# A change to a kernel

A Trainium2 kernel in raw Bass. Each change is traced through the code before it is run; then its result is given, and at the end why.

## The inputs

From the reference program:

~~~python
D_MODEL = 1024
BATCH = 1
SEQ = 512
DEPTH = 1
DEC_BATCH = 1
DEC_SEQ = 2048
PAST_LEN = 128
N_MEM = 256
BRANCH_W = 512
N_BRANCH = 3
EPS = 1e-6
GLA_HEADS = 4
GLA_DK = 64
GLA_DV = 128
GLA_RANK = 16
GLA_TAU = 16.0
GLA_CHUNK = 64
GLA_Q = GLA_HEADS * GLA_DK
GLA_V = GLA_HEADS * GLA_DV
DIFF_HEADS = 4
DIFF_HD = 64
DIFF_DV = 2 * DIFF_HD
DIFF_QK = DIFF_HEADS * 2 * DIFF_HD
DIFF_V = DIFF_HEADS * DIFF_DV
Q_BLOCK = 128
CROSS_HEADS = 4
CROSS_HD = 128
CROSS_Q = CROSS_HEADS * CROSS_HD
SPLITS = (GLA_Q, GLA_Q, GLA_V, 2 * GLA_RANK, BRANCH_W,
          DIFF_QK, DIFF_QK, DIFF_V, BRANCH_W,
          CROSS_Q, BRANCH_W, N_BRANCH * D_MODEL)
IN_COLS = GLA_Q * 2 + GLA_V + 2 * GLA_RANK + BRANCH_W + DIFF_QK * 2 + DIFF_V + BRANCH_W + CROSS_Q + BRANCH_W + N_BRANCH * D_MODEL
kernel_name = "hybrid_gla_diffattn_memxattn_encoder"
_drawn_inputs = setup_inputs
def setup_inputs(seed: int = 0) -> dict:
    key = jax.random.key(seed)
    ks = jax.random.split(key, 17)
    f32 = jnp.float32
    nrm = lambda k, s: jax.random.normal(k, s, f32)
    return {
        "x_prompt": nrm(ks[0], (BATCH, SEQ, D_MODEL)),
        "x_sample": nrm(ks[1], (DEC_BATCH, DEC_SEQ, D_MODEL)),
        "mem_prompt": nrm(ks[2], (BATCH, N_MEM, D_MODEL)),
        "mem_sample": nrm(ks[3], (DEC_BATCH, N_MEM, D_MODEL)),
        "norm_g": 1.0 + 0.02 * nrm(ks[4], (DEPTH, D_MODEL)),
        "w_in": nrm(ks[5], (DEPTH, D_MODEL, IN_COLS)) * D_MODEL ** -0.5,
        "gla_gate_w2": nrm(ks[6], (DEPTH, 2, GLA_RANK, GLA_Q)) * GLA_RANK ** -0.5,
        "gla_gate_b": 0.1 * nrm(ks[7], (DEPTH, 2, GLA_Q)),
        "gla_norm_g": 1.0 + 0.02 * nrm(ks[8], (DEPTH, GLA_DV)),
        "diff_lambda": 0.1 * nrm(ks[9], (DEPTH, 4, DIFF_HD)),
        "diff_norm_g": 1.0 + 0.02 * nrm(ks[10], (DEPTH, DIFF_DV)),
        "mem_norm_g": 1.0 + 0.02 * nrm(ks[11], (DEPTH, D_MODEL)),
        "w_mem_kv": nrm(ks[12], (DEPTH, D_MODEL, 2 * CROSS_Q)) * D_MODEL ** -0.5,
        "w_branch": nrm(ks[13], (DEPTH, N_BRANCH, BRANCH_W, D_MODEL)) * BRANCH_W ** -0.5,
        "w_out": nrm(ks[14], (DEPTH, D_MODEL, D_MODEL)) * D_MODEL ** -0.5,
        "final_norm_g": 1.0 + 0.02 * nrm(ks[15], (D_MODEL,)),
    }
def setup_inputs(seed=0):
    import zlib
    import numpy as np
    out = dict(_drawn_inputs(seed))
    spreads = {}
    factors = {'norm_g': 3.57,
     'gla_gate_b': 4.502,
     'gla_norm_g': 8.0,
     'diff_lambda': 8.0,
     'diff_norm_g': 8.0,
     'mem_norm_g': 8.0,
     'final_norm_g': 2.859}
    for name, (base, spread) in spreads.items():
        noise = np.random.default_rng([zlib.crc32(name.encode()), seed]).standard_normal(out[name].shape)
        drawn = base * np.exp(spread * noise) if base else spread * noise
        out[name] = __import__('jax').numpy.asarray(drawn.astype(out[name].dtype))
    for name, factor in factors.items():
        out[name] = (out[name] * factor).astype(out[name].dtype)
    return out
~~~

## The kernel

This version passes the check below. Parts that the changes do not touch are left out, as marked.

~~~python
import concourse.bass as bass
from concourse import mybir
from contextlib import ExitStack
import numpy as np
FP32 = mybir.dt.float32
FP32R = mybir.dt.float32r
I32 = mybir.dt.int32
ALU = mybir.AluOpType
ACT = mybir.ActivationFunctionType
AXX = mybir.AxisListType.X
P = 128
D = 1024
KT = D // P
SEQS = (512, 2048)
TOK = sum(SEQS)
# ... lines 16 to 18 left out
CH = 512
EPS = 1e-6
LAMBDA_INIT = 0.2
H = 4
GK = 64
GV = 128
RANK = 16
TAU = 16.0
W = 512
N_FEAT = 16
GQ_BLOCK, GK_BLOCK, DQ_BLOCK, DK_BLOCK, CQ_BLOCK = 0, 2, 4, 8, 12
SLOPES = [2.0 ** (-8.0 * (h + 1) / H) for h in range(H)]
# ... lines 31 to 37 left out
    def sb(self, name, shape, dtype=FP32):
        return self.ctx.enter_context(self.nc.sbuf_tensor(f"{self.phase}_{name}", shape, dtype))
    def ps(self, name, shape):
        return self.ctx.enter_context(self.nc.psum_tensor(f"{self.phase}_{name}", shape, FP32))
    def sem(self, name):
        s = self.nc.alloc_semaphore(f"{self.phase}_{name}")
        self.allocated.append(s)
        return s
# ... lines 46 to 57 left out
class Chain:
    def __init__(self, engine, semaphore, base=0):
        self.engine, self.semaphore, self.base, self.n = engine, semaphore, base, 0
    def __call__(self, instruction):
        self.n += 1
        instruction.then_inc(self.semaphore, 1)
        self.engine.wait_ge(self.semaphore, self.base + self.n)
# ... lines 65 to 76 left out
def phase_norm(nc, x_all, gains, ident_dram, hT_hi, hT_lo):
    with ExitStack() as ctx:
        m = Mem(nc, ctx, "norm")
        B = 2
# ... lines 81 to 85 left out
        stat = m.sb("stat", [P, B, 4])
# ... lines 87 to 89 left out
        consts_in = m.sem("consts_in")
# ... lines 91 to 94 left out
        hi_ready = m.sem("hi_ready")
        lo_ready = m.sem("lo_ready")
# ... lines 97 to 102 left out
        PER = RSQRT_STEPS + 1
# ... lines 104 to 131 left out
        def _(dve):
            dve.wait_ge(consts_in, 32)
            for g, (i0, i1) in enumerate(((0, n_x), (n_x, n))):
                with dve.Fori(i0, i1) as i:
                    for b in range(B):
                        step = Chain(dve, steps, i * (B * PER) + b * PER)
# ... lines 138 to 160 left out
def phase_project(nc, name, hT_hi, hT_lo, first_token, n_chunks, w_stream, n_stream, w_narrow, w_values, featT, narrowT, values):
    with ExitStack() as ctx:
        m = Mem(nc, ctx, name)
        NV, NN = len(w_values), len(w_narrow)
        SLOTS, BANKS, TT, COLS = 2, 4, CH // P, W // P
# ... lines 166 to 183 left out
        def resident_piece(u):
# ... lines 185 to 187 left out
            cols = slice(c * P, (c + 1) * P)
# ... lines 189 to 195 left out
        def _(sp):
# ... lines 197 to 200 left out
            with sp.Fori(0, n_chunks) as c:
                sp.wait_ge(unit_done, c * per)
                for k in range(KT):
                    cols = bass.ds(c * CH + first_token, CH)
# ... lines 205 to 290 left out
def phase_decay(nc, narrowT, w2, L_hi, L_lo):
    with ExitStack() as ctx:
# ... lines 293 to 306 left out
        hi_ready = m.sem("hi_ready")
        lo_ready = m.sem("lo_ready")
# ... lines 309 to 335 left out
        def _(act):
            act.preload_act_table_set("natural_log_exp_and_others")
            with act.Fori(0, n) as i:
                for b in range(B):
                    step = Chain(act, act_steps, i * (3 * B) + 3 * b)
# ... lines 341 to 380 left out
def phase_gla_forward(nc, featT, L_hi_dram, L_lo_dram, v_dram, sums_dram, picked_dram, diag_dram, ident_dram,
                      o_dram, qb_dram, kb_dram, decb_dram):
    with ExitStack() as ctx:
        m = Mem(nc, ctx, "glaf")
        S, PAIRS, NL = 2, H // 2, len(LEVELS)
        GROUP = 3
# ... lines 387 to 406 left out
        t_ps, d_ps = td_ps[:, 0], td_ps[:, 1]
        consts_in = m.sem("consts_in")
# ... lines 409 to 417 left out
        turned = m.sem("turned")
# ... lines 419 to 446 left out
        def _(pe):
            pe.wait_ge(consts_in, 64)
            pe.wait_ge(sums_ready, 1)
            def tile(j, i, b, group):
                pe.wait_ge(L_in[b], i * 32 + 32)
                for d in range(2):
                    for a in range(PAIRS):
                        pe.wait_ge(x_ready, j * Z + (d * PAIRS + a))
                        for g in range(N_TYPES // GROUP):
                            cols = slice(g * GROUP * P, (g + 1) * GROUP * P)
# ... lines 457 to 487 left out
                for h in range(H):
                    r = slice(GK * (h % 2), GK * (h % 2 + 1))
                    cols = slice(h // 2 * GV, (h // 2 + 1) * GV)
# ... lines 491 to 504 left out
        def _(act):
            act.preload_act_table(ACT.Exp)
            with act.Fori(0, TOK // P // S) as i:
                for b in range(S):
                    j = i * S + b
                    for d in range(2):
                        for a in range(PAIRS):
# ... lines 512 to 517 left out
                            act.activation(X[:, d, a].rearrange("p (g t) x -> p g (t x)", g=3), z_ps[:, :, 0:GROUP * P], ACT.Exp,
                                           scale=1.0 / TAU).then_inc(x_ready, 1)
# ... lines 520 to 543 left out
        def _(dve):
            dve.wait_ge(consts_in, 64)
            dve.tensor_copy(sums[:, :, :], sums_raw[:, :, :]).then_inc(sums_ready, 1)
            for group, (j0, j1) in enumerate(TILES):
# ... lines 548 to 552 left out
                with dve.Fori(j0 // S, j1 // S) as i:
                    for b in range(S):
# ... lines 555 to 557 left out
                        for d in range(2):
# ... lines 559 to 567 left out
                            if d == 0:
                                dve.wait_ge(pairs_done, j * PG + 1)
                                dve.tensor_tensor(att[:, :, :, :], att_ps[:, :, 0:PAIRS].rearrange("p z l a t -> p z l (a t)"),
                                                  diag[:, :].unsqueeze(1).unsqueeze(1).broadcast_to([P, 2, PAIRS, P]), ALU.mult).then_inc(picked_done, 1)
                            for n in range(NL):
                                dve.wait_ge(picked_done, j * PK + (1 + d * NL + n))
                                dve.wait_ge(pairs_done, j * PG + (1 + d * NGR + n // LG + 1))
                                dve.sem_inc(picks_started, 1)
# ... lines 576 to 585 left out
def phase_gla_backward(nc, v_dram, o_dram, qb_dram, kb_dram, decb_dram, gain_dram, ident_dram, oT):
    with ExitStack() as ctx:
        m = Mem(nc, ctx, "glab")
        S, PAIRS = 2, H // 2
# ... lines 590 to 599 left out
        stat = m.sb("stat", [P, 4, H])
# ... lines 601 to 604 left out
        t_ps = m.ps("t_ps", [P, S, H, P])
        consts_in = m.sem("consts_in")
# ... lines 607 to 614 left out
        turned = m.sem("turned")
# ... lines 616 to 618 left out
        STEPS = 4 + RSQRT_STEPS
# ... lines 620 to 627 left out
        def _(sp):
            sp.dma_start(gain[:, :], gain_dram).then_inc(consts_in, 16)
            sp.dma_start(ident[:, :], ident_dram).then_inc(consts_in, 16)
            def load(n, i, b, group, t0):
                sp.wait_ge(normed, i * S)
                sp.wait_ge(state_ready, i * S)
                sp.sem_inc(loads_started, 1)
# ... lines 635 to 642 left out
        def _(pe):
            pe.wait_ge(consts_in, 32)
            def tile(n, i, b, group, t0):
# ... lines 646 to 661 left out
                done.then_inc(turned, 1)
            groups(pe, tile)
        @block.vector
        def _(dve):
            dve.wait_ge(consts_in, 32)
            dve.tensor_scalar(gain[:, :], gain[:, :], GK ** -0.5, None, ALU.mult).then_inc(steps, 1)
            def tile(n, i, b, group, t0):
# ... lines 669 to 674 left out
                step = Chain(dve, steps, n * STEPS + 1)
# ... lines 676 to 682 left out
                dve.wait_ge(turned, i * S)
# ... lines 684 to 696 left out
        def _(act):
            act.preload_act_table(ACT.Exp)
            def tile(n, i, b, group, t0):
                act.wait_ge(turned, n + 1)
                act.wait_ge(stored[b], i * 16)
                act.activation(out[:, b].rearrange("p h t -> p (h t)"), t_ps[:, b].rearrange("p h t -> p (h t)"), ACT.Copy).then_inc(copied, 1)
# ... lines 703 to 707 left out
def phase_diff(nc, name, featT, v_dram, first, T, alibi_dram, slopes_dram, lambda_dram, ident_dram, o_dram):
    with ExitStack() as ctx:
        m = Mem(nc, ctx, name)
        S, HD, G, LAG = 2, 64, 4, 5
        nq, half = T // P, min(T, 1024)
        halves, KU = T // half, T // P // G
        SH = 2 * halves
        HB = 2 * G // nq if nq < 2 * G else 1
        U, BODIES = HB * nq, H // HB
        k_raw = m.sb("k_raw", [P, 2, T])
        k_hi, k_lo = (m.sb(f"k_{s}", [P, 2, T], FP32R) for s in ("hi", "lo"))
        v_raw = m.sb("v_raw", [P, nq, P])
# ... lines 720 to 739 stand in the diff
        t_ps = m.ps("t_ps", [P, 2, G * P])
        oT_ps = m.ps("oT_ps", [P, G * P])
        o_ps = m.ps("o_ps", [P, G, P])
        consts_in = m.sem("consts_in")
        cleared = m.sem("cleared")
# ... lines 745 to 763 stand in the diff
        turn_used = m.sem("turn_used")
        outT_ready = m.sem("outT_ready")
        inverse_taken = m.sem("inverse_taken")
        turned_back = m.sem("turned_back")
# ... lines 768 to 783 stand in the diff
                self.splits_v = (u - LAG) % nq == 0
                self.v_splits = c * HB + 1 + sum(s <= u for s in split_units)
                self.v_head = c * HB + (u - LAG) // nq
                self.s = self.n * KU
                self.e = self.n * SH
        def turns(engine, body):
            with engine.Fori(0, BODIES) as c:
                for u in range(U):
                    body(Unit(c, u), True)
            for u in range(LAG):
                body(Unit(BODIES, u), False)
        def slot(u, c):
            return (u.u * KU + c) % 2
        def one(ap, i):
            return ap[:, bass.ds(i, 1), :].rearrange("p o c -> p (o c)")
        def keys(b):
            return b // halves, slice(b % halves * half, (b % halves + 1) * half)
        @block.sync
        def _(sp):
            for dst, src in ((table[:, :], alibi_dram[:, ALIBI_MID - (T - P):ALIBI_MID + T]), (slopes[:, :, :], slopes_dram),
                             (lam_in[:, :, :, :], lambda_dram), (ident[:, :], ident_dram)):
                sp.dma_start(dst, src).then_inc(consts_in, 16)
            def load_v(h):
                if h:
                    sp.wait_ge(v_ready, h + (1 if nq > LAG else 2))
                sp.dma_start(v_raw[:, :, :], v_dram[first:first + T, h * P:(h + 1) * P].rearrange("(n p) v -> p n v", p=P)).then_inc(v_in, 16)
            for h in range(H):
                if h:
                    sp.wait_ge(k_ready, h * SH)
                src = featT[DK_BLOCK + h, :, first:first + T].rearrange("(i d) t -> d i t", i=2)
                for r in (slice(0, HD), slice(HD, P)):
                    sp.dma_start(k_raw[r], src).then_inc(k_in, 16)
                if h == 0 or nq > LAG:
# ... lines 817 to 861 stand in the diff
            pe.sem_inc(scores_done, SCORES0)
            pe.sem_inc(turned, TURNED0)
            pe.sem_inc(turn_used, USED0)
            pe.wait_ge(consts_in, 64)
            pe.wait_ge(cleared, 3)
            pe.matmul(oT_ps[:, :], ident[:, :], a[:, 0, 0, 0:G * P], start=True, stop=False)
            def scores(u, b):
                i, cols = keys(b)
                if b == 0:
                    pe.wait_ge(q_ready, u.n + (1 + Q0))
                if u.tile == 0:
                    pe.wait_ge(k_ready, u.h * SH + (b + 1))
                pe.wait_ge(biased, u.e + (b - 1 + BIASED0))
                for c in range(half // 512):
                    for n, part in enumerate((k_hi, k_lo)):
                        done = pe.matmul(s_ps[:, b % 2, c * 512:(c + 1) * 512], q[:, u.slot, i],
                                         part[:, i, cols.start + c * 512:cols.start + (c + 1) * 512], start=n == 0, stop=n == 1)
                done.then_inc(scores_done, 1)
# ... lines 880 to 885 stand in the diff
                    done = pe.transpose(t_ps[:, slot(u, c), j * P:(j + 1) * P], a[:, u.group, j, kt * P:(kt + 1) * P], ident[:, :])
                done.then_inc(turned, 1)
            def values(u, c):
                if c == 0:
                    pe.wait_ge(v_ready, u.v_splits)
                    if u.starts_out:
                        pe.wait_ge(outT_ready, u.out + 1)
                pe.wait_ge(lo_ready, u.s + (c + 1 + LO0))
                kt, s = u.quarter * KU + c, slot(u, c)
                product3(pe, oT_ps[:, :], v_hi[:, kt], v_lo[:, kt], aT_hi[:, s], aT_lo[:, s], kt == 0, kt == nq - 1).then_inc(turn_used, 1)
            def turn_back(u):
                pe.wait_ge(outT_ready, u.out + 1)
                pe.wait_ge(scaled, u.out)
                for j in range(G):
                    done = pe.transpose(o_ps[:, j], outT[:, j * P:(j + 1) * P], ident[:, :])
                done.then_inc(turned_back, 1)
            def turn(u, has_scores):
# ... lines 903 to 910 stand in the diff
                if u.starts_out:
                    turn_back(u)
                for c in range(KU):
                    values(u, c)
                    if c + 2 < KU:
                        transposes(u, c + 2)
                        score(c + 2)
            turns(pe, turn)
            turn_back(Unit(BODIES, LAG))
        @block.scalar
        def _(act):
            act.preload_act_table(ACT.Exp)
            act.wait_ge(lam_steps, 2)
            act.activation(lam[:, 2:4], lam[:, 0:2], ACT.Exp).then_inc(lam_exp, 1)
# ... lines 925 to 943 stand in the diff
                act.activation(outT[:, :], oT_ps[:, :], ACT.Copy).then_inc(outT_ready, 1)
                act.wait_ge(scaled, u.out)
                act.activation(inverse_out[:, :], inverse[:, u.out_slot, :, 0], ACT.Copy).then_inc(inverse_taken, 1)
            def scale_output(u):
                act.wait_ge(turned_back, u.out + 1)
                act.wait_ge(inverse_taken, u.out + 1)
                act.wait_ge(stored[u.out_slot], u.out_turn * 16)
                for j in range(G):
                    done = act.activation(o[:, u.out_slot, j], o_ps[:, j], ACT.Identity, scale=inverse_out[:, j:j + 1])
                done.then_inc(scaled, 1)
                act.wait_ge(scaled, u.out + 1)
                act.dma_start(o_dram[bass.ds(u.out * (G * P), G * P), :].rearrange("(j p) v -> p j v", p=P), o[:, u.out_slot]).then_inc(stored[u.out_slot], 16)
            def turn(u, has_scores):
# ... lines 957 to 964 stand in the diff
                if u.splits_v:
                    act.wait_ge(v_in, u.v_head * 16 + 16)
                    act.wait_ge(turn_used, u.s + USED0)
# ... lines 968 to 985 stand in the diff
            scale_output(last)
            n_out = BODIES * (U // G) + 2
            for b in range(2):
                act.wait_ge(stored[b], n_out // 2 * 16)
# ... lines 990 to 999 stand in the diff
            step = Chain(dve, lam_steps)
            step(dve.tensor_tensor(lam_products[:, :, :], lam_in[:, :, 0], lam_in[:, :, 1], ALU.mult))
            step(dve.tensor_reduce(lam[:, 0:2], lam_products[:, :, :], AXX, ALU.add))
            dve.wait_ge(lam_exp, 1)
            step(dve.tensor_tensor(lam[:, 4:5], lam[:, 3:4], lam[:, 2:3], ALU.subtract))
            step(dve.tensor_scalar(lam[:, 5:6], lam[:, 4:5], 1.0, -LAMBDA_INIT, ALU.mult, ALU.add))
            dve.wait_ge(v_hi_ready, 1)
            dve.tensor_tensor(v_lo[:, :, :], v_raw[:, :, :], v_hi[:, :, :], ALU.subtract).then_inc(v_ready, 1)
            def bias_max(u, b):
# ... lines 1009 to 1015 stand in the diff
                dve.sem_inc(dve_passed, 1)
                at = MAX + 2 * i + f
                dve.tensor_tensor_reduce(out=p[:, u.slot, i, cols], in0=s_ps[:, b % 2, 0:half], in1=table[:, start + cols.start:start + cols.stop],
                                         scale=1.0, scalar=stat[:, u.slot, at - 1:at] if f else -3.0e38, op0=ALU.add, op1=ALU.max,
                                         accum_out=stat[:, u.slot, at:at + 1]).then_inc(biased, 1)
# ... lines 1021 to 1040 stand in the diff
                        i, cols = keys(b)
                        dve.wait_ge(k_hi_ready, u.h * SH + (b + 1))
                        dve.tensor_tensor(k_lo[:, i, cols], k_raw[:, i, cols], k_hi[:, i, cols], ALU.subtract).then_inc(k_ready, 1)
                if u.splits_v:
                    dve.wait_ge(v_hi_ready, u.v_splits)
                    dve.tensor_tensor(v_lo[:, :, :], v_raw[:, :, :], v_hi[:, :, :], ALU.subtract).then_inc(v_ready, 1)
# ... lines 1047 to 1056 stand in the diff
        m = Mem(nc, ctx, "cross")
        S, HD = 2, P
        MT = N_MEM // P
        SCALE = HD ** -0.5
        kT = m.sb("kT", [P, 2, H, N_MEM])
        v = m.sb("v", [P, 2, MT, H * HD])
        q = m.sb("q", [P, S, H, P])
        p = m.sb("p", [P, S, H, N_MEM])
        pT = m.sb("pT", [P, S, MT, H, P])
        o = m.sb("o", [P, S, H, HD])
        ident = m.sb("ident", [P, P])
        stat = m.sb("stat", [P, S, 4, H])
        MAX, NEG_MAX, SUM, RSUM = range(4)
        s_ps = m.ps("s_ps", [P, H, N_MEM])
        t_ps = m.ps("t_ps", [P, 2, 2, 512])
        o_ps = m.ps("o_ps", [P, S, H, HD])
        consts_in = m.sem("consts_in")
        q_in = m.sems("q_in", S)
        scores_done = m.sem("scores_done")
        stat_steps = m.sem("stat_steps")
        max_ready = m.sem("max_ready")
        p_ready = m.sem("p_ready")
        sums_inverted = m.sem("sums_inverted")
        turned = m.sem("turned")
# ... lines 1081 to 1092 left out
        def _(sp):
            sp.dma_start(ident[:, :], ident_dram).then_inc(consts_in, 16)
            for g in range(2):
                rows_of = slice(g * N_MEM, (g + 1) * N_MEM)
                sp.dma_start(kT[:, g], kT_dram[:, :, rows_of].rearrange("h p s -> p h s")).then_inc(consts_in, 16)
                sp.dma_start(v[:, g], v_dram[rows_of, :].rearrange("(n p) v -> p n v", p=P)).then_inc(consts_in, 16)
            def load(n, i, b, g):
                sp.wait_ge(scores_done, i * S)
                sp.dma_start(q[:, b], featT[CQ_BLOCK:CQ_BLOCK + H, :, bass.ds(n * P, P)].rearrange("h p t -> p h t")).then_inc(q_in[b], 16)
            tiles(sp, load)
        @block.tensor
        def _(pe):
            pe.wait_ge(consts_in, 16 * 5)
            def tile(n, i, b, g):
                pe.wait_ge(q_in[b], i * 16 + 16)
                pe.wait_ge(p_ready, n)
                for h in range(H):
                    done = pe.matmul(s_ps[:, h], q[:, b, h], kT[:, g, h], start=True, stop=True)
                done.then_inc(scores_done, 1)
                pe.wait_ge(p_ready, n + 1)
                pe.wait_ge(pT_ready, i * (2 * S))
                for k in range(MT):
                    for h in range(H):
                        done = pe.transpose(t_ps[:, b, k, h * P:(h + 1) * P], p[:, b, h, k * P:(k + 1) * P], ident[:, :])
                    done.then_inc(turned, 1)
# ... lines 1118 to 1125 left out
        def _(act):
            act.preload_act_table(ACT.Exp)
            def tile(n, i, b, g):
                act.wait_ge(max_ready, n + 1)
                act.wait_ge(turned, i * (2 * S))
                for h in range(H):
                    done = act.activation(p[:, b, h], s_ps[:, h], ACT.Exp, bias=stat[:, b, NEG_MAX, h:h + 1], scale=SCALE,
                                          accum_out=stat[:, b, SUM, h:h + 1])
                done.then_inc(p_ready, 1)
# ... lines 1135 to 1146 left out
        def _(dve):
            def tile(n, i, b, g):
                dve.wait_ge(scores_done, n + 1)
                dve.wait_ge(scaled, i * S)
                dve.tensor_reduce(stat[:, b, MAX], s_ps[:, :, :], AXX, ALU.max).then_inc(stat_steps, 1)
                dve.wait_ge(stat_steps, n + 1)
                dve.tensor_scalar(stat[:, b, NEG_MAX], stat[:, b, MAX], -SCALE, None, ALU.mult).then_inc(max_ready, 1)
                dve.wait_ge(p_ready, n + 1)
                dve.reciprocal(stat[:, b, RSUM], stat[:, b, SUM]).then_inc(sums_inverted, 1)
                dve.wait_ge(pv_done, i * S)
                for k in range(MT):
                    dve.wait_ge(turned, n * 2 + (k + 1))
                    dve.tensor_copy(pT[:, b, k].rearrange("p h t -> p (h t)"), t_ps[:, b, k]).then_inc(pT_ready, 1)
            tiles(dve, tile)
def phase_heads(nc, diff_o, cross_o, gains_dram, ident_dram, oT):
    with ExitStack() as ctx:
        m = Mem(nc, ctx, "heads")
        S, NO = 2, 2
# ... lines 1165 to 1168 left out
        stat = m.sb("stat", [P, 4, H])
        out = m.sb("out", [P, S, NO, H * P])
        t_ps = m.ps("t_ps", [P, S, NO, H * P])
        consts_in = m.sem("consts_in")
# ... lines 1173 to 1175 left out
        turned = m.sem("turned")
# ... lines 1177 to 1180 left out
        STEPS = 3 + RSQRT_STEPS
        @block.sync
        def _(sp):
            sp.dma_start(gain[:, :], gains_dram).then_inc(consts_in, 16)
            sp.dma_start(ident[:, :], ident_dram).then_inc(consts_in, 16)
            for g, (t0, t1) in enumerate(((0, SEQS[0]), (SEQS[0], TOK))):
                heads = diff_o[g][2 * CH:, :].rearrange("(h t) v -> t h v", h=H)
                with sp.Fori(0, (t1 - t0) // P // S) as i:
                    for b in range(S):
                        sp.wait_ge(turned, i * S + t0 // P)
# ... lines 1191 to 1193 left out
        def _(dve):
            dve.wait_ge(consts_in, 32)
            dve.tensor_scalar(gain[:, :], gain[:, :], 1.0 - LAMBDA_INIT, None, ALU.mult).then_inc(steps, 1)
            with dve.Fori(0, n_i) as i:
                for b in range(S):
                    dve.wait_ge(o_in[b], i * (16 * NO) + 16 * NO)
                    dve.wait_ge(normed, i * S + b)
                    step = Chain(dve, steps, (i * S + b) * STEPS + 1)
# ... lines 1202 to 1235 left out
def phase_merge(nc, x_all, hT_hi, hT_lo, oT, w_z, w_gb, w_o, final_gain, ident_dram, y):
    with ExitStack() as ctx:
        m = Mem(nc, ctx, "merge")
        S, NZ, NG, NO, NB, WT = 2, 12, 24, KT, 3, W // P
        UNITS, COMB, TT, NC = NZ + NG + NO, NZ + NG, CH // P, TOK // CH
# ... lines 1241 to 1255 left out
        stat = m.sb("stat", [P, 4, TT])
# ... lines 1257 to 1259 left out
        consts_in = m.sem("consts_in")
# ... lines 1261 to 1269 left out
        combined = m.sem("combined")
        steps = m.sem("steps")
        out_copied = m.sem("out_copied")
        turned = m.sem("turned")
# ... lines 1274 to 1278 left out
        Z_STEPS, G_STEPS, T_STEPS = 3, 4, RSQRT_STEPS + 1
        STEPS = NZ * Z_STEPS + NO * G_STEPS + T_STEPS
# ... lines 1281 to 1335 left out
        def _(act):
# ... lines 1337 to 1345 left out
            def chunk(c, last):
# ... lines 1347 to 1372 left out
                for t in range(TT):
                    act.wait_ge(added, c * TT + (t + 1))
                    act.wait_ge(squared, c * TT + t)
                    act.activation(sq[:, :], x[:, t], ACT.Square, accum_out=stat[:, 0, t:t + 1]).then_inc(squared, 1)
# ... lines 1377 to 1380 left out
        def _(pool):
            def low(c, n, s, kt):
                pool.wait_ge(hi_split, c * UNITS + n + 1)
                pool.tensor_tensor(w_lo[:, s, 0:kt], raw[:, s, 0:kt], w_hi[:, s, 0:kt], ALU.subtract).then_inc(lo_split, 1)
# ... lines 1385 to 1390 left out
        def _(pe):
            def z_unit(c, n, s, first):
                if first:
                    pe.wait_ge(out_copied, c * NO)
                else:
                    pe.wait_ge(combined, c * COMB + n + (1 - S))
# ... lines 1397 to 1402 left out
            def gb_unit(c, n, s, b):
                pe.wait_ge(combined, c * COMB + n + (1 - S))
# ... lines 1405 to 1411 left out
            pe.wait_ge(consts_in, 32)
            with pe.Fori(0, NC) as c:
# ... lines 1414 to 1421 left out
                for n in range(NO):
                    s = n % S
                    if n < S:
                        pe.wait_ge(combined, c * COMB + (COMB + n + 1 - S))
# ... lines 1426 to 1428 left out
                    for k in range(KT):
                        if n == 0 and k == KT - 1:
                            pe.wait_ge(combined, c * COMB + COMB)
# ... lines 1432 to 1434 left out
                for t in range(TT):
# ... lines 1436 to 1438 left out
                    done.then_inc(turned, 1)
        @block.vector
        def _(dve):
            dve.wait_ge(consts_in, 32)
            with dve.Fori(0, NC) as c:
                with dve.Fori(0, NZ // S) as i:
                    for s in range(S):
                        step = Chain(dve, steps, c * STEPS + i * (S * Z_STEPS) + s * Z_STEPS)
# ... lines 1447 to 1452 left out
                        dve.tensor_tensor(br_lo[:, bass.ds(n, 1)].rearrange("p a t -> p (a t)"), total[:, :],
                                          br_hi[:, bass.ds(n, 1)].rearrange("p a t -> p (a t)"), ALU.subtract).then_inc(combined, 1)
                with dve.Fori(0, NG // (S * NB)) as i:
                    for j in range(S * NB):
                        s, b, d = j % S, j % NB, j // NB
                        n = i * (S * NB) + (NZ + j)
                        if b == 0:
                            step = Chain(dve, steps, c * STEPS + i * (S * G_STEPS) + (NZ * Z_STEPS + d * G_STEPS))
                        dve.wait_ge(sig_ready, c * COMB + n + 1)
                        dve.wait_ge(combined, c * COMB + n)
                        if b == 0:
                            dve.tensor_tensor(total[:, :], branch_acc[:, s], sig[:, s], ALU.mult).then_inc(combined, 1)
                            continue
                        step(dve.tensor_tensor(tmp[:, :], branch_acc[:, s], sig[:, s], ALU.mult))
                        if b == 1:
                            dve.tensor_tensor(total[:, :], total[:, :], tmp[:, :], ALU.add).then_inc(combined, 1)
# ... lines 1469 to 1473 left out
                        dve.tensor_tensor(lo, total[:, :], hi, ALU.subtract).then_inc(combined, 1)
                for t in range(TT):
                    dve.wait_ge(turned, c * TT + (t + 1))
                    dve.wait_ge(x_in[t], c * 16 + 16)
                    dve.tensor_tensor(x[:, t], tp[:, t % S], x[:, t], ALU.add).then_inc(added, 1)
                step = Chain(dve, steps, c * STEPS + (NZ * Z_STEPS + NO * G_STEPS))
# ... lines 1480 to 1482 left out
                for t in range(TT):
                    dve.scalar_tensor_tensor(x[:, t], x[:, t], stat[:, 2, t:t + 1], gain[:, :], ALU.mult, ALU.mult).then_inc(normed, 1)
def build(nc, x_all, gains, w_stream, w_glr, w_values, w_mem, w_mem_values, w2, gla_sums, gla_picked, gla_diag,
# ... lines 1486 to 1489 left out
    featT, glrT = scratch("featT", N_FEAT, P, TOK), scratch("glrT", P, TOK)
# ... lines 1491 to 1502 left out
    phase_gla_forward(nc, featT, L_hi, L_lo, gla_v, gla_sums, gla_picked, gla_diag, ident, gla_o, qb, kb, decb)
    phase_gla_backward(nc, gla_v, gla_o, qb, kb, decb, gla_gain, ident, oT)
    for g, T in enumerate(SEQS):
        phase_diff(nc, f"diff{g}", featT, diff_v, sum(SEQS[:g]), T, alibi, slopes, lambdas, ident, diff_o[g])
    phase_cross(nc, featT, memkT, mem_v, ident, cross_o)
    phase_heads(nc, diff_o, cross_o, diff_gain, ident, oT)
    phase_merge(nc, x_all, hT_hi, hT_lo, oT, w_z, w_gb, w_o, final_gain, ident, y)
OFFSETS = dict(zip(
    ("g_q", "g_k", "g_v", "g_lr", "z_a", "d_q", "d_k", "d_v", "z_b", "c_q", "z_c", "gate"),
    np.cumsum([0, H * GK, H * GK, W, 2 * RANK, W, W, W, W, W, W, W]).tolist()))
def column_block(w, start, width=P):
    return np.ascontiguousarray(w[:, start:start + width].reshape(-1, P, width).transpose(1, 0, 2))
def blocks(w, start, n):
    return [column_block(w, start + P * j) for j in range(n)]
def on_partitions(a):
    return np.ascontiguousarray(np.broadcast_to(a, (P, *a.shape)))
def layout(x_prompt, x_sample, mem_prompt, mem_sample, norm_g, w_in, gla_gate_w2, gla_gate_b, gla_norm_g,
           diff_lambda, diff_norm_g, mem_norm_g, w_mem_kv, w_branch, w_out, final_norm_g):
    w, at = w_in[0], OFFSETS
    w2 = np.zeros((2 * RANK + 1, 2, H * GK), w.dtype)
    for d in range(2):
        w2[d * RANK:(d + 1) * RANK, d] = gla_gate_w2[0, d]
# ... lines 1525 to 1531 stand in the diff
        "w_stream": np.stack(blocks(w, at["g_q"], 2) + blocks(w, at["g_k"], 2) + blocks(w, at["d_q"], H)
                             + blocks(w, at["d_k"], H) + blocks(w, at["c_q"], H)),
        "w_glr": column_block(w, at["g_lr"]),
        "w_values": np.stack([column_block(w, at["g_v"], W), column_block(w, at["d_v"], W)]),
        "w_mem": np.stack(blocks(w_mem_kv[0], 0, H)),
        "w_mem_values": column_block(w_mem_kv[0], W, W),
        "w2": w2.reshape(2 * RANK + 1, -1),
        "gla_sums": sums.reshape(P, 2, -1),
        "gla_picked": picked,
        "gla_diag": 2 * np.eye(P, dtype=np.float32),
        "gla_gain": on_partitions(gla_norm_g[0]),
        "alibi": (-distance).astype(np.float32),
        "slopes": on_partitions(slopes),
        "lambdas": on_partitions(diff_lambda[0].reshape(2, 2, -1)),
        "diff_gain": on_partitions(diff_norm_g[0]),
        "w_z": np.stack(blocks(w, at["z_a"], H) + blocks(w, at["z_b"], H) + blocks(w, at["z_c"], H)),
        "w_gb": np.stack([np.concatenate([column_block(w, at["gate"] + b * D + d * P), column_block(w_branch[0, b], d * P)], 1)
                          for d in range(KT) for b in range(3)]),
        "w_o": np.stack(blocks(w_out[0], 0, KT)),
        "final_gain": on_partitions(final_norm_g),
        "ident": np.eye(P, dtype=np.float32),
# ... lines 1553 to 1564 left out
~~~

## The check

Each version is built for the chip and then run in the instruction-level simulator with its race detector on. The run must end, and the outputs must be finite and agree with the reference within bounds. A version can fail by a data race, a semaphore race, a deadlock, NaN or inf, wrong values, a read of memory that it has not written, or a refusal by the build. The simulator fills memory that was never written with NaN and refuses most reads of bytes that still belong to an earlier tile.

## Change 1, to the kernel above

~~~diff
--- before.py
+++ after.py
@@ -720,20 +720,20 @@
         v_hi, v_lo = (m.sb(f"v_{s}", [P, nq, P], FP32R) for s in ("hi", "lo"))
         q_raw = m.sb("q_raw", [P, S, 2, P])
         q = m.sb("q", [P, S, 2, P], FP32R)
-        q_scale = m.sb("q_scale", [P, 1])
         table = m.sb("table", [P, 2 * T - P])
         p = m.sb("p", [P, S, 2, T])
         a = m.sb("a", [P, 2, G, T])
         aT_hi, aT_lo = (m.sb(f"aT_{s}", [P, 2, G * P], FP32R) for s in ("hi", "lo"))
         outT = m.sb("outT", [P, G * P])
         o = m.sb("o", [P, 2, G, P])
-        slopes = m.sb("slopes", [P, H, 3])
+        slopes = m.sb("slopes", [P, H + 2, 3])
         lam_in = m.sb("lam_in", [P, 2, 2, HD])
         lam_products = m.sb("lam_products", [P, 2, HD])
         lam = m.sb("lam", [P, 6])
         ident = m.sb("ident", [P, P])
         stat = m.sb("stat", [P, S, 10])
         MAX, NEG_MAX, SUM, RATIO = 0, 4, 6, 8
+        parts = m.sb("parts", [P, S, 2, 2])
         inverse = m.sb("inverse", [P, 2, G, 2])
         inverse_out = m.sb("inverse_out", [P, G])
         s_ps = m.ps("s_ps", [P, 2, 1024])
@@ -745,19 +745,18 @@
         k_in, k_hi_ready, k_ready = (m.sem(f"k_{s}") for s in ("in", "hi_ready", "ready"))
         v_in, v_hi_ready, v_ready = (m.sem(f"v_{s}") for s in ("in", "hi_ready", "ready"))
         q_in = m.sems("q_in", S)
-        q_scale_ready = m.sem("q_scale_ready")
-        q_steps = m.sem("q_steps")
+        q_scaled = m.sem("q_scaled")
         q_ready = m.sem("q_ready")
         scores_done = m.sem("scores_done")
         biased = m.sem("biased")
         max_ready = m.sem("max_ready")
         p_ready = m.sem("p_ready")
-        inverted = m.sem("inverted")
-        ratio_ready = m.sem("ratio_ready")
+        ratio_steps = m.sem("ratio_steps")
         lam_steps = m.sem("lam_steps")
         lam_exp = m.sem("lam_exp")
-        p_scaled = m.sem("p_scaled")
         combined = m.sem("combined")
+        far_scaled = m.sem("far_scaled")
+        far_combined = m.sem("far_combined")
         turned = m.sem("turned")
         hi_ready = m.sem("hi_ready")
         lo_ready = m.sem("lo_ready")
@@ -768,16 +767,19 @@
         scaled = m.sem("scaled")
         stored = m.sems("stored", 2)
         sp_passed, act_passed, dve_passed, pool_passed = (m.sem(f"{e}_passed") for e in ("sp", "act", "dve", "pool"))
-        SCORES0, BIASED0, Q0, TURNED0, LO0, USED0, COMBINED0 = SH, 2, 1, 3 * KU, 1, 1, 2
+        SCORES0, BIASED0, Q0, TURNED0, LO0, USED0, COMBINED0 = SH, 2, 1, 3 * KU, 1, 1, 3
         split_units = [u for u in range(U) if (u - LAG) % nq == 0]
+        near, far = slice(0, T // 2), slice(T // 2, T)
         block = m.block()
         class Unit:
             def __init__(self, c, u):
                 self.u, self.n, self.h, self.tile = u, c * U + u, c * HB + u // nq, u % nq
                 self.slot, self.turn = u % S, c * (U // S) + u // S
-                self.old, self.old_group = (u - 2) % G, (u - 2) // G % 2
+                self.next_h = c * HB + (u + 1) // nq
+                self.old_free = c * (U * KU) + (KU * (G * ((u - 1) // G) + 1) + TURNED0)
+                self.old_h, self.old_slot, self.old, self.old_group = c * HB + (u - 1) // nq, (u - 1) % S, (u - 1) % G, (u - 1) // G % 2
                 self.quarter, self.group = (u - LAG) % G, (u - LAG) // G % 2
-                self.group_combined = c * U + G * ((u - LAG) // G) + G + 2 + COMBINED0
+                self.group_combined = c * U + G * ((u - LAG) // G) + G + 1 + COMBINED0
                 self.out = c * (U // G) + (u - 1) // G
                 self.out_slot, self.out_turn = (u - 1) // G % 2, c * (U // G // 2) + (u - 1) // G // 2
                 self.starts_out, self.ends_out = u % G == 1, u % G == 0
@@ -817,45 +819,40 @@
                     load_v(h)
                 with sp.Fori(0, nq // S) as i:
                     for b in range(S):
-                        sp.wait_ge(q_ready, i * S + (h * nq + b - S + 1 + Q0))
+                        sp.wait_ge(q_ready, i * S + (h * nq + b - 1 + Q0))
                         sp.sem_inc(sp_passed, 1)
                         src = featT[DQ_BLOCK + h, :, bass.ds(i * (S * P) + (b * P + first), P)].rearrange("(i d) t -> d i t", i=2)
                         for r in (slice(0, HD), slice(HD, P)):
                             sp.dma_start(q_raw[r, b], src).then_inc(q_in[b], 16)
                 if h and nq <= LAG:
                     load_v(h)
+            sp.wait_ge(q_ready, H * nq - 1 + Q0)
+            for r in (slice(0, HD), slice(HD, P)):
+                sp.dma_start(q_raw[r, 0], featT[DQ_BLOCK, :, first:first + P].rearrange("(i d) t -> d i t", i=2)).then_inc(q_in[0], 16)
         @block.gpsimd
         def _(pool):
             pool.sem_inc(q_ready, Q0)
-            pool.sem_inc(combined, COMBINED0)
+            pool.sem_inc(far_combined, COMBINED0)
             pool.memset(a[:, 1], 0.0).then_inc(cleared, 1)
-            pool.wait_ge(consts_in, 64)
             pool.wait_ge(cleared, 3)
-            low = slice(HD, P)
-            def turn(u, scores):
-                if scores:
-                    pool.wait_ge(q_in[u.slot], u.turn * 32 + 32)
-                    pool.wait_ge(scores_done, u.e + (SCORES0 - SH))
-                    if u.tile == 0:
-                        pool.wait_ge(q_scale_ready, u.h + 1)
-                    pool.wait_ge(combined, u.n + COMBINED0)
-                    pool.sem_inc(pool_passed, 1)
-                    pool.tensor_scalar(q_raw[:, u.slot], q_raw[:, u.slot], q_scale[:, 0:1], None, ALU.mult).then_inc(q_steps, 1)
-                    pool.wait_ge(q_steps, u.n * 2 + 1)
-                    pool.sem_inc(pool_passed, 1)
-                    pool.tensor_copy(q[:, u.slot], q_raw[:, u.slot]).then_inc(q_steps, 1)
-                    pool.wait_ge(q_steps, u.n * 2 + 2)
-                    pool.sem_inc(pool_passed, 1)
-                    pool.tensor_tensor(q[low, u.slot], q_raw[low, u.slot], q[low, u.slot], ALU.subtract).then_inc(q_ready, 1)
-                    pool.wait_ge(q_ready, u.n + (1 + Q0))
-                elif u.u >= 2:
+            def query_low(n, b):
+                pool.wait_ge(q_scaled, n * 2 + 2)
+                pool.sem_inc(pool_passed, 1)
+                pool.tensor_tensor(q[HD:P, b], q_raw[HD:P, b], q[HD:P, b], ALU.subtract).then_inc(q_ready, 1)
+                pool.wait_ge(q_ready, n + (1 + Q0))
+                pool.sem_inc(pool_passed, 1)
+            query_low(0, 0)
+            def turn(u, has_scores):
+                if has_scores:
+                    query_low(u.n + 1, (u.u + 1) % S)
+                elif u.u:
                     return
-                else:
-                    pool.wait_ge(combined, u.n + COMBINED0)
-                pool.wait_ge(p_scaled, u.n)
-                pool.wait_ge(turned, (u.n - u.u) * KU + KU * (G * ((u.u - 2) // G) + 1) + TURNED0)
+                pool.wait_ge(far_scaled, u.n + 1)
+                pool.wait_ge(turned, u.old_free)
                 pool.sem_inc(pool_passed, 1)
-                pool.tensor_tensor(a[:, u.old_group, u.old], p[:, u.slot, 1], p[:, u.slot, 0], ALU.add).then_inc(combined, 1)
+                pool.tensor_tensor(a[:, u.old_group, u.old, far], p[:, u.old_slot, 1, far], p[:, u.old_slot, 0, far], ALU.add).then_inc(far_combined, 1)
+                pool.wait_ge(far_combined, u.n + (1 + COMBINED0))
+                pool.sem_inc(pool_passed, 1)
             turns(pool, turn)
         @block.tensor
         def _(pe):
@@ -880,6 +877,7 @@
             def transposes(u, c):
                 if c == 0:
                     pe.wait_ge(combined, u.group_combined)
+                    pe.wait_ge(far_combined, u.group_combined)
                 pe.wait_ge(lo_ready, u.s + (c - 1 + LO0))
                 kt = u.quarter * KU + c
                 for j in range(G):
@@ -903,8 +901,8 @@
                 def score(b):
                     if has_scores and b < SH:
                         scores(u, b)
+                transposes(u, 0)
                 score(0)
-                transposes(u, 0)
                 if KU > 1:
                     transposes(u, 1)
                 score(1)
@@ -925,19 +923,30 @@
             act.wait_ge(v_in, 16)
             act.activation(v_hi[:, :, :], v_raw[:, :, :], ACT.Copy).then_inc(v_hi_ready, 1)
             act.wait_ge(cleared, 3)
+            act.wait_ge(consts_in, 64)
             def high(u, c):
                 act.wait_ge(turned, u.s + (c + 1 + TURNED0))
                 act.wait_ge(turn_used, u.s + (c - 1 + USED0))
                 act.activation(aT_hi[:, slot(u, c)], t_ps[:, slot(u, c)], ACT.Copy).then_inc(hi_ready, 1)
-            def exponentials(u, i):
-                act.wait_ge(max_ready, u.n * 2 + (i + 1))
+            def exponentials(u, b):
+                i, cols = keys(b)
+                s, h = (u.old_slot, u.old_h) if i else (u.slot, u.h)
+                act.wait_ge(max_ready, u.n * 2 + (1 - i))
                 act.sem_inc(act_passed, 1)
-                act.activation(p[:, u.slot, i], p[:, u.slot, i], ACT.Exp, bias=stat[:, u.slot, NEG_MAX + i:NEG_MAX + i + 1],
-                               scale=one(slopes, u.h)[:, 1:2], accum_out=stat[:, u.slot, SUM + i:SUM + i + 1]).then_inc(p_ready, 1)
-            def scale_probs(u):
-                b = (u.u - 1) % S
-                act.wait_ge(ratio_ready, u.n + 1)
-                act.activation(p[:, b, 1], p[:, b, 1], ACT.Identity, scale=stat[:, b, RATIO:RATIO + 1]).then_inc(p_scaled, 1)
+                act.activation(p[:, s, i, cols], p[:, s, i, cols], ACT.Exp, bias=stat[:, s, NEG_MAX + i:NEG_MAX + i + 1],
+                               scale=one(slopes, h + 1)[:, 1:2], accum_out=parts[:, s, i, b % halves:b % halves + 1]).then_inc(p_ready, 1)
+            def queries_of(n, h, b, turn, scores):
+                act.wait_ge(q_in[b], turn * 32 + 32)
+                act.wait_ge(scores_done, scores)
+                act.sem_inc(act_passed, 1)
+                act.activation(q[:, b], q_raw[:, b], ACT.Identity, scale=one(slopes, h + 1)[:, 0:1]).then_inc(q_scaled, 1)
+                act.wait_ge(q_scaled, n * 2 + 1)
+                act.sem_inc(act_passed, 1)
+                act.activation(q_raw[:, b], q_raw[:, b], ACT.Identity, scale=one(slopes, h + 1)[:, 0:1]).then_inc(q_scaled, 1)
+            def scale_far(u):
+                act.wait_ge(ratio_steps, u.n * 3 + 3)
+                act.activation(p[:, u.old_slot, 1, far], p[:, u.old_slot, 1, far], ACT.Identity,
+                               scale=stat[:, u.old_slot, RATIO:RATIO + 1]).then_inc(far_scaled, 1)
             def take_output(u):
                 act.wait_ge(turn_used, u.s + USED0)
                 act.wait_ge(turned_back, u.out)
@@ -957,8 +966,6 @@
                 if has_scores and u.tile == 0:
                     act.wait_ge(k_in, u.h * 32 + 32)
                     act.wait_ge(scores_done, u.e + SCORES0)
-                    act.sem_inc(act_passed, 1)
-                    act.activation(q_scale[:, :], one(slopes, u.h)[:, 0:1], ACT.Copy).then_inc(q_scale_ready, 1)
                     for b in range(SH):
                         i, cols = keys(b)
                         act.activation(k_hi[:, i, cols], k_raw[:, i, cols], ACT.Copy).then_inc(k_hi_ready, 1)
@@ -968,18 +975,26 @@
                     act.activation(v_hi[:, :, :], v_raw[:, :, :], ACT.Copy).then_inc(v_hi_ready, 1)
                 if u.starts_out:
                     take_output(u)
-                for c in range(min(KU, 2)):
-                    high(u, c)
+                later = has_scores or u.u == 0
+                high(u, 0)
+                if later:
+                    exponentials(u, halves)
+                if KU > 1:
+                    high(u, 1)
                 if has_scores:
-                    exponentials(u, 0)
-                if has_scores or u.u == 0:
-                    scale_probs(u)
-                for c in range(2, KU):
-                    high(u, c)
+                    queries_of(u.n + 1, u.next_h, (u.u + 1) % S, u.turn + u.u % S, u.e + SCORES0)
+                if later and halves > 1:
+                    exponentials(u, halves + 1)
+                for c in range(2, max(KU, halves + 2)):
+                    if c < KU:
+                        high(u, c)
+                    if c == max(KU, halves + 2) - 1 and later:
+                        scale_far(u)
+                    if has_scores and c - 2 < halves:
+                        exponentials(u, c - 2)
                 if u.starts_out:
                     scale_output(u)
-                if has_scores:
-                    exponentials(u, 1)
+            queries_of(0, 0, 0, 0, SCORES0)
             turns(act, turn)
             last = Unit(BODIES, LAG)
             take_output(last)
@@ -990,10 +1005,13 @@
         @block.vector
         def _(dve):
             dve.sem_inc(biased, BIASED0)
+            dve.sem_inc(combined, COMBINED0)
             dve.sem_inc(lo_ready, LO0)
             dve.memset(a[:, 0], 0.0).then_inc(cleared, 1)
             dve.memset(p[:, :, :, :], 0.0)
             dve.memset(inverse[:, :, :, :], 1.0)
+            dve.memset(parts[:, :, :, 0:1], 1.0)
+            dve.memset(parts[:, :, :, 1:2], 0.0)
             dve.memset(stat[:, :, :], 1.0).then_inc(cleared, 1)
             dve.wait_ge(cleared, 3)
             dve.wait_ge(consts_in, 64)
@@ -1009,7 +1027,9 @@
                 i, cols = keys(b)
                 f, start = b % halves, T - P - u.tile * P
                 if b == 0:
-                    dve.wait_ge(combined, u.n + (1 + COMBINED0))
+                    dve.wait_ge(combined, u.n + COMBINED0)
+                if b == halves - 1:
+                    dve.wait_ge(far_combined, u.n + COMBINED0)
                 if f:
                     dve.wait_ge(biased, u.e + (b + BIASED0))
                 dve.wait_ge(scores_done, u.e + (b + 1 + SCORES0))
@@ -1021,20 +1041,25 @@
                 if f == halves - 1:
                     dve.wait_ge(biased, u.e + (b + 1 + BIASED0))
                     dve.tensor_scalar(stat[:, u.slot, NEG_MAX + i:NEG_MAX + i + 1], stat[:, u.slot, at:at + 1],
-                                      one(slopes, u.h)[:, 2:3], None, ALU.mult).then_inc(max_ready, 1)
+                                      one(slopes, u.h + 1)[:, 2:3], None, ALU.mult).then_inc(max_ready, 1)
+            def ratio(u):
+                b, j, g = u.old_slot, u.old, u.old_group
+                dve.wait_ge(p_ready, u.e + SH // 2)
+                if u.starts_out:
+                    dve.wait_ge(inverse_taken, u.out + 1)
+                step = Chain(dve, ratio_steps, u.n * 3)
+                step(dve.tensor_tensor(stat[:, b, SUM:SUM + 2].unsqueeze(2), parts[:, b, :, 0:1], parts[:, b, :, 1:2], ALU.add))
+                step(dve.reciprocal(inverse[:, g, j], stat[:, b, SUM:SUM + 2]))
+                step(dve.tensor_scalar(stat[:, b, RATIO:RATIO + 1], inverse[:, g, j, 1:2], stat[:, b, SUM:SUM + 1],
+                                       lam[:, 5:6], ALU.mult, ALU.mult))
             def low(u, c):
                 dve.wait_ge(hi_ready, u.s + (c + 1))
                 dve.tensor_tensor(aT_lo[:, slot(u, c)], t_ps[:, slot(u, c)], aT_hi[:, slot(u, c)], ALU.subtract).then_inc(lo_ready, 1)
-            def ratio(u):
-                b, j, g = (u.u - 1) % S, (u.u - 1) % G, (u.u - 1) // G % 2
-                dve.wait_ge(p_ready, u.n * 2)
-                dve.wait_ge(combined, u.n + COMBINED0)
-                if u.starts_out:
-                    dve.wait_ge(inverse_taken, u.out + 1)
-                dve.reciprocal(inverse[:, g, j], stat[:, b, SUM:SUM + 2]).then_inc(inverted, 1)
-                dve.wait_ge(inverted, u.n + 1)
-                dve.tensor_scalar(stat[:, b, RATIO:RATIO + 1], inverse[:, g, j, 1:2], stat[:, b, SUM:SUM + 1],
-                                  lam[:, 5:6], ALU.mult, ALU.mult).then_inc(ratio_ready, 1)
+            def combine(u):
+                dve.wait_ge(turned, u.old_free)
+                dve.sem_inc(dve_passed, 1)
+                dve.scalar_tensor_tensor(a[:, u.old_group, u.old, near], p[:, u.old_slot, 1, near], stat[:, u.old_slot, RATIO:RATIO + 1],
+                                         p[:, u.old_slot, 0, near], ALU.mult, ALU.add).then_inc(combined, 1)
             def turn(u, has_scores):
                 if has_scores and u.tile == 0:
                     for b in range(SH):
@@ -1047,10 +1072,12 @@
                 for b in range(SH):
                     if has_scores:
                         bias_max(u, b)
+                    if b == SH - 2 and (has_scores or u.u == 0):
+                        ratio(u)
                     if b < KU:
                         low(u, b)
-                    if b == 1 and (has_scores or u.u == 0):
-                        ratio(u)
+                if has_scores or u.u == 0:
+                    combine(u)
             turns(dve, turn)
 def phase_cross(nc, featT, kT_dram, v_dram, ident_dram, o_dram):
     with ExitStack() as ctx:
@@ -1525,7 +1552,7 @@
         w2[2 * RANK, d] = gla_gate_b[0, d]
     sums, picked = gla_matrices()
     distance = np.abs(np.arange(ALIBI_W)[None, :] - ALIBI_MID - np.arange(P)[:, None])
-    slopes = np.array([[64 ** -0.5 / s, s, -s] for s in SLOPES], np.float32)
+    slopes = np.array([[64 ** -0.5 / s, s, -s] for s in (1.0, *SLOPES, 1.0)], np.float32)
     return {
         "x_all": np.concatenate([x_prompt[0], x_sample[0], mem_prompt[0], mem_sample[0]]),
         "gains": on_partitions(np.stack([norm_g[0], mem_norm_g[0]])),
~~~

### Trace

1. Hunks, in order.
   - Allocations: `q_scale` goes, `slopes` grows to `[P, H + 2, 3]`, `parts` `[P, S, 2, 2]` is new.
   - Semaphores: `q_scaled`, `ratio_steps`, `far_scaled` and `far_combined` replace `q_scale_ready`, `q_steps`, `inverted`, `ratio_ready` and `p_scaled`.
   - Unit: `COMBINED0` 2→3, `near`/`far` halves, old tile is now u-1, new `old_free`, `group_combined`, `next_h`.
   - SP: a later `q_ready` bound and one extra final query load.
   - Pool: only `query_low` and the far combine.
   - PE: wait on `far_combined`; `transposes(u, 0)` precedes `score(0)`.
   - ACT: query scaling, exponentials per half and one turn late for i=1, `scale_far`.
   - DVE: memsets of `parts`, `ratio` with a sum, near `combine`.
   - Host: `slopes` gets a 1.0 row at each end.

2. Constants. T=512: nq 4, halves 1, KU 1, SH 2, HB 2, U 8, BODIES 2. T=2048: nq 16, halves 2, KU 4, SH 4, HB 1, U 16, BODIES 4.

3. SBUF for T=2048, bytes per partition. The large tiles: k 49152, v 24576, `q_raw` and `q` 4096, `table` 15872, `p` 32768, `a` 65536, `aT` 8192, `outT` 2048, `o` 4096, in all 206336. The small ones: 72+1024+512+24+512+80+32+64+16 = 2336. The sum is 208672. The Trainium skill's SBUF page leaves about 208 KiB (212992) usable, so about 4 KiB remain.

4. Slope indices. `old_h` at c=0, u=0 is (-1)//nq = -1, so `one(slopes, h + 1)` takes row 0. `next_h` in the last turn is H, row 5 of 6. Real heads use rows 1..4, and `bias_max` also uses `u.h + 1`. The reads on ACT follow the new `act.wait_ge(consts_in, 64)`; Pool, whose wait was removed, no longer reads a constant.

5. Query path. Could `q_raw` be reloaded too early? Load n waits `q_ready` n-1+Q0, meaning `query_low(n-2)`, the slot's previous reader, is done; n=0 and n=1 wait for 0 and 1, both met by Q0. ACT's query n+1 waits `q_in[b]` at (n+1)//2*32+32, which is `u.turn + u.u % S`, and `scores_done` at `u.e + SCORES0`, so turn n-1's matmuls from that `q` slot are finished. The in-place scale waits `q_scaled` 2n+1 and Pool waits 2n+2. PE waits `q_ready` n+2. The last turn needs query H*nq in slot 0; the extra SP load supplies it, after `H * nq - 1 + Q0`. Ordered on every trip.

6. SP could stall ahead of a query. For T=512, head 2's loads follow `load_v(1)`, which waits `v_ready` 3, reached by the split in turn 5. Query 8 is first needed by ACT in turn 7. For T=2048, `load_v(1)` waits 2, reached in turn 5, and query 16 is needed in turn 15. No cycle.

7. Exponentials. The i=1 call of turn n waits `max_ready` 2n, both maxima of tile n-1; the i=0 call waits 2n+1. `p_ready` gains SH per turn, i=1 first, so `u.e + SH // 2` in `ratio` covers all four sums of the old tile. With halves=1 the second `parts` column stays at the memset 0. In turn 0 the old tile is dummy: `p` is 0, NEG_MAX 1, so exp gives e; the i=0 part is 1. Everything stays finite. `parts` is cleared before the `stat` memset that increments `cleared`, on the same strict-FIFO engine, and ACT waits for 3.

8. Is `parts` or `stat` overwritten while read? Tile u+1's `exponentials` wait for maxima that DVE issues after `ratio(u)`, whose steps `Chain` has waited for. NEG_MAX of tile u-2 is rewritten in turn u, after `ratio(u-1)` waited for the exponentials using it. RATIO is read by `scale_far`; DVE passes `far_combined` next turn before rewriting it. The operands also fit: `SUM` unsqueezed is [P,2,1], matching `parts[:, b, :, 0:1]`.

9. Reuse of `p`. `bias_max(u, 0)` waits `combined` n+3, the near combine of turn u-1, i.e. tile u-2. At T=2048 b=0 writes columns 0..1023, exactly `near`; b=1 reaches `far` and waits `far_combined` n+3 at `halves - 1`. At T=512 b=0 writes all 512 columns and takes both waits. Does the combine see finished values? `ratio` waits `p_ready` before `combine`; Pool waits `far_scaled` n+1, and `scale_far` waits `ratio_steps` 3n+3. Near applies the ratio inside `scalar_tensor_tensor` and far through ACT, once each.

10. Reuse of `a`. Turn 5 transposes group 0 with `group_combined` = 0+4+1+3 = 8, the combines of turns 0..4, tiles -1..3. Turn 9 needs 12, turns 0..8; turn 1 needs 4, turn 0. Turn 0 gives 0. The overwriting side: tile u-1 of group g waits `turned` through turn 4g, when group g-2's last transpose ran. For u=9, g=2: KU*9+TURNED0, through turn 8. For u=0: KU*(-3)+3KU = 0. The tail keeps the arithmetic, and Pool, ACT and DVE all process tail u=0.

11. Deadlock, T=2048 middle turn. PE: transpose 0, score 0, transpose 1, score 1, values 0, transpose 2, score 2, values 1, and on. DVE: bias 0, low 0, bias 1, low 1, bias 2, ratio, low 2, bias 3, low 3, combine. ACT: high 0, exp i=1 first half, high 1, queries, second half, high 2, exp 0, high 3, `scale_far`, exp 1. Exp 0 needs bias 1; bias 1 needs Pool's previous far combine, whose `scale_far` is in ACT's previous turn. `ratio` needs only ACT's early i=1 calls and follows bias 2, whose score 2 needs transpose 2, which needs low 0. High 3 needs transpose 3, which needs low 1. Every edge goes back. PE's first transpose needs combines of an earlier turn.

12. T=512. DVE: bias 0, ratio, low 0, bias 1, combine. ACT: high 0, exp i=1, queries, `scale_far`, exp i=0; `range(2, 3)` runs both last calls. Score 1 waits `biased` `u.e + 2`, all earlier turns. At starts_out, `ratio` waits `inverse_taken`, issued by `take_output` earlier in ACT's turn, and the slot read holds group g-2. No loop forms.

13. PSUM and semaphores. Each `t_ps` slot is one 2 KiB bank; `low` follows `hi_ready`, and a rewrite waits `lo_ready` c-1+LO0, the previous use of that slot. `combined` is now incremented by DVE alone, `far_combined` by Pool alone, `q_scaled` by ACT alone. New vector operands start at partition 0, Pool's pair at 64, and Pool touches no PSUM. The ScalarE page of the Trainium skill puts identity-type functions in every table set, so Identity beside Exp is sound.

14. Weighing. No fault was found. The riskiest new access is the `far` half of `p`, shared by ACT, Pool and DVE; `dve.wait_ge(far_combined, u.n + COMBINED0)` at `b == halves - 1` closes it. What remains is builder handling of the shifted register index and left-out lines. The forecast is a pass.

Verdict before the run: it passes the check (chance of passing: 85 in 100).

### Result

The version passed the check.

## Why change 1 passed

A near version was refused by the build:

~~~text
ValueError: I-4302 (InstTensorTensor): ins[0], tensor 'diff0_t_ps', is in PSUM, which the Pool engine (nc.gpsimd) cannot read or write, and the compiler refuses it. Issue this instruction on nc.vector or nc.scalar, or give it a tensor in SBUF
  line 849, in _: turns(pool, turn)
  line 790, in turns: body(Unit(c, u), True)
  line 844, in turn: low(u, c)
  line 840, in low: pool.tensor_tensor(aT_lo[:, slot(u, c)], t_ps[:, slot(u, c)], aT_hi[:, slot(u, c)], ALU.subtract).then_inc(lo_ready, 1)
~~~

From that version to this one (the hunks that bear on the fault; 7 others are left out):

~~~diff
--- before.py
+++ after.py
@@ -829,5 +833,5 @@
         def _(pool):
             pool.sem_inc(q_ready, Q0)
-            pool.sem_inc(lo_ready, LO0)
+            pool.sem_inc(far_combined, COMBINED0)
             pool.memset(a[:, 1], 0.0).then_inc(cleared, 1)
             pool.wait_ge(cleared, 3)
@@ -836,15 +840,18 @@
                 pool.sem_inc(pool_passed, 1)
                 pool.tensor_tensor(q[HD:P, b], q_raw[HD:P, b], q[HD:P, b], ALU.subtract).then_inc(q_ready, 1)
-            def low(u, c):
-                pool.wait_ge(hi_ready, u.s + (c + 1))
-                pool.tensor_tensor(aT_lo[:, slot(u, c)], t_ps[:, slot(u, c)], aT_hi[:, slot(u, c)], ALU.subtract).then_inc(lo_ready, 1)
+                pool.wait_ge(q_ready, n + (1 + Q0))
+                pool.sem_inc(pool_passed, 1)
             query_low(0, 0)
             def turn(u, has_scores):
-                for c in range(min(KU, 2)):
-                    low(u, c)
                 if has_scores:
                     query_low(u.n + 1, (u.u + 1) % S)
-                for c in range(2, KU):
-                    low(u, c)
+                elif u.u:
+                    return
+                pool.wait_ge(far_scaled, u.n + 1)
+                pool.wait_ge(turned, u.old_free)
+                pool.sem_inc(pool_passed, 1)
+                pool.tensor_tensor(a[:, u.old_group, u.old, far], p[:, u.old_slot, 1, far], p[:, u.old_slot, 0, far], ALU.add).then_inc(far_combined, 1)
+                pool.wait_ge(far_combined, u.n + (1 + COMBINED0))
+                pool.sem_inc(pool_passed, 1)
             turns(pool, turn)
         @block.tensor
@@ -993,4 +1007,5 @@
             dve.sem_inc(biased, BIASED0)
             dve.sem_inc(combined, COMBINED0)
+            dve.sem_inc(lo_ready, LO0)
             dve.memset(a[:, 0], 0.0).then_inc(cleared, 1)
             dve.memset(p[:, :, :, :], 0.0)
@@ -1036,9 +1053,12 @@
                 step(dve.tensor_scalar(stat[:, b, RATIO:RATIO + 1], inverse[:, g, j, 1:2], stat[:, b, SUM:SUM + 1],
                                        lam[:, 5:6], ALU.mult, ALU.mult))
+            def low(u, c):
+                dve.wait_ge(hi_ready, u.s + (c + 1))
+                dve.tensor_tensor(aT_lo[:, slot(u, c)], t_ps[:, slot(u, c)], aT_hi[:, slot(u, c)], ALU.subtract).then_inc(lo_ready, 1)
             def combine(u):
-                dve.wait_ge(turned, (u.n - u.u) * KU + (KU * (G * ((u.u - 1) // G) + 1) + TURNED0))
+                dve.wait_ge(turned, u.old_free)
                 dve.sem_inc(dve_passed, 1)
-                dve.scalar_tensor_tensor(a[:, u.old_group, u.old], p[:, u.old_slot, 1], stat[:, u.old_slot, RATIO:RATIO + 1], p[:, u.old_slot, 0],
-                                         ALU.mult, ALU.add).then_inc(combined, 1)
+                dve.scalar_tensor_tensor(a[:, u.old_group, u.old, near], p[:, u.old_slot, 1, near], stat[:, u.old_slot, RATIO:RATIO + 1],
+                                         p[:, u.old_slot, 0, near], ALU.mult, ALU.add).then_inc(combined, 1)
             def turn(u, has_scores):
                 if has_scores and u.tile == 0:
@@ -1055,4 +1075,6 @@
                     if b == SH - 2 and (has_scores or u.u == 0):
                         ratio(u)
+                    if b < KU:
+                        low(u, b)
                 if has_scores or u.u == 0:
                     combine(u)
~~~

The rule comes from the PSUM skill page ("POOL/GpSimd cannot touch PSUM. Ever.") and from the message, and they agree. `t_ps` is made by `m.ps`, so every reader of it must be off Pool.

The near version put `low` in the gpsimd block: `pool.tensor_tensor(aT_lo[:, slot(u, c)], t_ps[:, slot(u, c)], aT_hi[:, slot(u, c)], ALU.subtract)`. The message names that line, `ins[0]` and `diff0_t_ps`.

The passing version issues the same subtraction as `dve.tensor_tensor(...)`. Its one PSUM input is within the page's limit of one for VectorE. The seed moves too, to `dve.sem_inc(lo_ready, LO0)`, so DVE alone raises `lo_ready`.

Pool takes the far half of the combine instead, whose operands `a` and `p` come from `m.sb`.

That split opens the other risk: `p[..., far]` is scaled by ACT, read by Pool and overwritten by DVE. `pool.wait_ge(far_scaled, u.n + 1)` orders the first pair. `dve.wait_ge(far_combined, u.n + COMBINED0)` at `b == halves - 1` orders the second: it needs n+3, the seed of 3 plus turns 0 to n-1, so tile n-2 has been read. What removing either wait would do is not run.

On a chip. No chip run of this version is shown, and a pass in the simulator leaves that open.

The trace in hindsight. The forecast was right. One clause is false: step 1 calls SP's `q_ready` bound later, but with S = 2 the old `b - S + 1 + Q0` and the new `b - 1 + Q0` are the same number, and step 5 uses the right value. The clause that meets the near version's refusal is in step 13, "Pool touches no PSUM": Pool's operands are `q`, `q_raw`, `a` and `p`, all SBUF. Step 9 closes the larger risk, the reuse of `p`.

Recounted: 206336 + 2336 = 208672 bytes, about 4 KiB below the about 208 KiB usable; `group_combined` 8 at turn 5 and 12 at turn 9; `old_free` 0 at u=0.

The pass settles, for the build and simulator, step 14's doubts about the shifted slope index and the left-out lines. Step 13's remark on Pool's partitions is brief: `query_low` starts at partition 64, the far combine at 0, and `pool.wait_ge(q_ready, n + (1 + Q0))` and, before the next turn's `query_low`, `pool.wait_ge(far_combined, u.n + (1 + COMBINED0))` separate them.

To carry over. When work moves between engines, check the memory of every operand first: a subtraction that reads a PSUM tile may go to VectorE, not Pool. When one buffer's halves are then split between engines, check that each half's next writer waits for that half's own reader.
